# A change to a kernel

A Trainium2 kernel in raw Bass. Each change is traced through the code before it is run; then its result is given, and at the end why.

## The inputs

From the reference program:

~~~python
D_MODEL = 1024
BATCH = 1
SEQ = 512
DEPTH = 1
DEC_BATCH = 8
DEC_SEQ = 4
PAST_LEN = 2048
PAGE_SIZE = 128
CONV_W = D_MODEL // 2
CONV_K = 3
HEAD_DIM = 64
N_HEADS = (D_MODEL // 2) // HEAD_DIM
N_KV = 2
GROUP = N_HEADS // N_KV
ATT_W = N_HEADS * HEAD_DIM
KV_W = N_KV * HEAD_DIM
WINDOW = 128
Q_BLOCK = WINDOW
ATT_SCALE = HEAD_DIM ** -0.5
N_BRANCH = 2
IN_W = 3 * CONV_W + ATT_W + 2 * KV_W + N_BRANCH * D_MODEL
N_EXPERTS = 32
TOP_K = 4
D_FF = D_MODEL
SWIGLU_ALPHA = 1.702
SWIGLU_LIMIT = 7.0
MOE_BLOCK = 128
PLE_DIM = 256
RMS_EPS = 1e-5
kernel_name = "hybrid_gated_conv_swa_moe_step"
_drawn_inputs = setup_inputs
def setup_inputs(seed: int = 0) -> dict:
    key = jax.random.key(seed)
    ks = jax.random.split(key, 32)
    f32 = jnp.float32
    wb = min(WINDOW, PAST_LEN)
    nrm = lambda k, shape, s: jax.random.normal(k, shape, f32) * s
    gain = lambda k, shape: 1.0 + 0.01 * jax.random.normal(k, shape, f32)
    return {
        "x_prompt": nrm(ks[0], (BATCH, SEQ, D_MODEL), 1.0),
        "x_sample": nrm(ks[1], (DEC_BATCH, DEC_SEQ, D_MODEL), 1.0),
        "state_conv": nrm(ks[2], (DEPTH, DEC_BATCH, CONV_K - 1, CONV_W), 0.5),
        "cache_k": nrm(ks[3], (DEPTH, DEC_BATCH, wb, N_KV, HEAD_DIM), 1.0),
        "cache_v": nrm(ks[4], (DEPTH, DEC_BATCH, wb, N_KV, HEAD_DIM), 1.0),
        "p_prompt": nrm(ks[5], (DEPTH, BATCH, SEQ, PLE_DIM), 1.0),
        "p_sample": nrm(ks[6], (DEPTH, DEC_BATCH, DEC_SEQ, PLE_DIM), 1.0),
        "g_mix": gain(ks[7], (DEPTH, D_MODEL)),
        "w_in": nrm(ks[8], (DEPTH, D_MODEL, IN_W), D_MODEL ** -0.5),
        "conv_w": nrm(ks[9], (DEPTH, CONV_K, CONV_W), CONV_K ** -0.5),
        "sinks": nrm(ks[10], (DEPTH, N_HEADS), 0.5),
        "w_branch": nrm(ks[11], (DEPTH, N_BRANCH, CONV_W, D_MODEL), CONV_W ** -0.5),
        "w_out": nrm(ks[12], (DEPTH, D_MODEL, D_MODEL), D_MODEL ** -0.5),
        "g_ffn": gain(ks[13], (DEPTH, D_MODEL)),
        "w_router": nrm(ks[14], (DEPTH, D_MODEL, N_EXPERTS), D_MODEL ** -0.5),
        "b_router": nrm(ks[15], (DEPTH, N_EXPERTS), 0.01),
        "w_up": nrm(ks[16], (DEPTH, N_EXPERTS, D_MODEL, 2 * D_FF), D_MODEL ** -0.5),
        "b_up": nrm(ks[17], (DEPTH, N_EXPERTS, 2 * D_FF), 0.01),
        "w_down": nrm(ks[18], (DEPTH, N_EXPERTS, D_FF, D_MODEL), D_FF ** -0.5),
        "b_down": nrm(ks[19], (DEPTH, N_EXPERTS, D_MODEL), 0.01),
        "g_ple": gain(ks[20], (DEPTH, D_MODEL)),
        "w_ple_gate": nrm(ks[21], (DEPTH, D_MODEL, D_MODEL), D_MODEL ** -0.5),
        "w_ple": nrm(ks[22], (DEPTH, PLE_DIM, D_MODEL), PLE_DIM ** -0.5),
        "g_final": gain(ks[23], (D_MODEL,)),
    }
def setup_inputs(seed=0):
    import zlib
    import numpy as np
    out = dict(_drawn_inputs(seed))
    spreads = {}
    factors = {'b_up': 8.0, 'b_down': 8.0, 'g_ple': 200.0, 'g_final': 196.224}
    for name, (base, spread) in spreads.items():
        noise = np.random.default_rng([zlib.crc32(name.encode()), seed]).standard_normal(out[name].shape)
        drawn = base * np.exp(spread * noise) if base else spread * noise
        out[name] = __import__('jax').numpy.asarray(drawn.astype(out[name].dtype))
    for name, factor in factors.items():
        out[name] = (out[name] * factor).astype(out[name].dtype)
    return out
~~~

## The kernel

This version passes the check below. Parts that the changes do not touch are left out, as marked.

~~~python
import math
from contextlib import ExitStack
import numpy as np
import concourse.bass as bass
from concourse import mybir
F32 = mybir.dt.float32
F32R = mybir.dt.float32r
I32 = mybir.dt.int32
U32 = mybir.dt.uint32
ALU = mybir.AluOpType
ACT = mybir.ActivationFunctionType
AX_X = mybir.AxisListType.X
P = 128
D = 1024
KT = D // P
SEQ = 512
NSEQ, TDEC = 8, 4
TS = NSEQ * TDEC
# ... lines 19 to 21 left out
HALF = T // 2
QD = D // 4
RF = [P, P, P, P, P]
WF = [D, D, D, D, QD]
# ... lines 26 to 32 left out
NEXP, TOPK = 32, 4
FF = D
# ... lines 35 to 39 left out
CH = 2048
PP_ORDER = [4, 0, 1, 2, 3]
PP_BANK = [1, 4, 1, 1, 4]
# ... lines 43 to 50 left out
Z_CHUNKS = 9
PAIRS = 4
BR_CHUNKS = 3 * PAIRS
WO_CHUNKS = 4
WO_COL = [0, 2, 1, 3]
NM = Z_CHUNKS + BR_CHUNKS + WO_CHUNKS
UPC, DNC = 8, 4
BLK = UPC + DNC
PEEL = 3
MAXOVER = (T * TOPK - NEXP) // CAP
NB = NEXP + MAXOVER
ROWS_DUMP = T + P
PLE_CHUNKS = 4
def tiles_after(c):
    return 2 * (c + 1)
TB = tiles_after(Z_CHUNKS + BR_CHUNKS - 1) + NT
ROUT = 8
X_SLOT = [0, 1, 2, 2, 3]
R0S = 5
def build(nc, A, O):
    with ExitStack() as ctx:
        def sem(name):
            return ctx.enter_context(nc.semaphore(name))
        SB0 = (nc.sbuf_base + 31) // 32 * 32
        nc.alloc_sbuf_tensor("slab", [P, 212800 // 4], F32)
        def at(name, shape, dt, off):
            n = int(np.prod(shape[1:])) * 4
            assert off + n <= 212800, (name, off + n)
# ... lines 79 to 84 stand in the diff
        R0 = 12 * CB
        R1 = R0 + 2 * KT * T * 4
        R2 = R1 + 2 * KT * T * 4
        RC = R2 + 39680
        aTh = at("aTh", [P, KT, T], F32R, R0)
        aTl = at("aTl", [P, KT, T], F32R, R0 + KT * T * 4)
        yTh = at("yTh", [P, 2 * CT, T], F32R, R1)
        yTl = at("yTl", [P, 2 * CT, T], F32R, R1 + KT * T * 4)
        xin = at("xin", [P, NT, D], F32, R1)
        brow = at("brow", [NEXP, 3 * D], F32, R1 + NT * D * 4)
        bhi = at("bhi", [NEXP, 3 * D], F32R, XA)
        blo = at("blo", [NEXP, 3 * D], F32R, XB)
        ckrow = at("ckrow", [P, NSEQ, P], F32, XA + 12288)
        ksT = at("ksT", [P, NSEQ, P], F32, XB)
        vc = at("vc", [P, NSEQ, P], F32, XB + 12288)
        Ss = at("Ss", [P, 2, 160], F32, XB + 4096)
        PsT = at("PsT", [P, 2, P], F32, XB + 5376)
        PsN = at("PsN", [TS, 2, P], F32, XB + 6400)
        crow = at("crow", [18, CW], F32, XB + 7424)
        strow = at("strow", [16, CW], F32, R1 + 32768)
        S = at("S", [P, NH, 256], F32, XA)
        PT = at("PT", [P, 2 * NH, P], F32, XA + 8192)
        off = R2
        upP = at("upP", [P, CT, SEQ + 2], F32, off); off += (CT * (SEQ + 2) * 4 + 31) // 32 * 32
        upS = at("upS", [P, CT, NSEQ, TDEC + 2], F32, off); off += (CT * NSEQ * 6 * 4 + 31) // 32 * 32
        gmix = at("gmix", [P, D], F32, off)
# ... lines 111 to 126 left out
        wo_h = [wh[1], wh[2], wh[0], at("wo_h3", [P, CH], F32R, 8 * CB)]
        wo_l = [wl[1], wl[2], wl[0], at("wo_l3", [P, CH], F32R, 9 * CB)]
        hrow = at("hrow", [P, NT, D], F32, R0)
        mrow = at("mrow", [P, 2, D], F32, R1)
        gffn = at("gffn", [P, D], F32, R1 + 20480)
# ... lines 132 to 151 left out
        before = at("before", [P, NT, NEXP], F32, off); off += (NT * NEXP * 4 + 31) // 32 * 32
# ... lines 153 to 162 left out
        xg = at("xg", [P, D], F32, R2 + 13824)
# ... lines 164 to 167 left out
        yrow = at("yrow", [P, D], F32, R0 + 12288)
# ... lines 169 to 183 left out
        bd3 = at("bd3", [3 * NEXP, D], F32R, R2 + 13824)
# ... lines 185 to 188 left out
        pp = at("pp", [P, NT, D], F32, R2 + 17920)
        pl_h = at("pl_h", [P, CH], F32R, R1 + 8192)
        pl_l = at("pl_l", [P, CH], F32R, 3 * CB)
        prow = at("prow", [P, NT, PLE], F32, 2 * CB)
# ... lines 193 to 196 left out
        nTh = at("nTh", [P, 2, KT, P], F32R, 7 * CB)
        nTl = at("nTl", [P, 2, KT, P], F32R, 11 * CB)
        xnb = at("xnb", [P, 3, D], F32, R0)
        yl = at("yl", [P, D], F32R, R0 + 12288)
        yh = at("yh", [P, D], F32R, R0 + 16384)
        gfin = at("gfin", [P, D], F32, R0 + 20480)
        nS = at("nS", [P, KT, TS], F32, R0 + 24576)
        gple = at("gple", [P, D], F32, R0 + 26848)
        gpl4 = at("gpl4", [P, QD], F32, R0 + 33120)
        sqj = at("sqj", [P, D], F32, R2 + 5120)
# ... lines 207 to 212 left out
        gate_r = [at("gate_r0", [P, CH], F32, R1 + 16384), raw[4], raw[5], raw[6]]
        gate_l = [at(f"gate_l{g}", [P, CH], F32R, o) for g, o in enumerate((R1 + 16384, 4 * CB, 5 * CB, 6 * CB))]
        gate_h = [at(f"gate_h{g}", [P, CH], F32R, o) for g, o in enumerate((R1 + 8192, 8 * CB, 9 * CB, 10 * CB))]
        off = RC
        def small(name, shape, dt=F32):
            nonlocal off
            t = at(name, shape, dt, off)
            off += (int(np.prod(shape[1:])) * 4 + 31) // 32 * 32
# ... lines 221 to 260 left out
        m_dram = nc.dram_tensor("m_rows", (T, D), F32, kind="Internal").ap()
        h_dram = nc.dram_tensor("h_rows", (T, D), F32, kind="Internal").ap()
        bs_dram = nc.dram_tensor("bias_parts", (NEXP, 2, 3 * D), F32, kind="Internal").ap()
        landed = [sem(f"landed{s}") for s in range(BLK)]
        rounded = sem("rounded")
        split_done = sem("split_done")
        tiles_done = sem("tiles_done")
# ... lines 268 to 404 left out
        used = [7, 6, 6, 6] + [0] * 8
        @block.sync
        def _(sp):
            for i in range(NT):
                src = A["x_prompt"][0, P * i:P * i + P] if i < 4 else A["x_sample"].rearrange("n t d -> (n t) d")
                sp.dma_start(xin[0:ROWS[i], i, :], src).then_inc(x_in[i], 16)
                if i == 0:
                    sp.dma_start(gmix[:], A["g_mix"].broadcast_to([P, D])).then_inc(g_in, 16)
                    sp.dma_start(ident[:], A["c_ident"]).then_inc(g_in, 16)
                if i == 3:
                    sp.dma_start(raw[0][:], A["w_mix"][0]).then_inc(landed[0], 16)
            for c in range(1, RAW_MIX):
                sp.dma_start(raw[c][:], A["w_mix"][c]).then_inc(landed[c], 16)
            for t, n in ((negd, "c_negd"), (biass, "c_biass"), (sinks_s, "sink_rows"),
                         (cwT, "conv_cols"), (padr, "c_pad"), (tok1, "c_tok")):
                sp.dma_start(t[:], A[n]).then_inc(c_in, 16)
            sp.dma_start(sinkb[:], A["sinks"].broadcast_to([P, NH])).then_inc(c_in, 16)
            sp.dma_start(brow[:, 0:2 * FF], A["b_up"][0]).then_inc(br_in, 16)
            sp.dma_start(brow[:, 2 * FF:], A["b_down"][0]).then_inc(br_in, 16)
            sp.dma_start(ckrow[:], A["cache_k"][0].rearrange("n w g d -> w n (g d)")).then_inc(ck_in, 16)
            sp.dma_start(vc[:], A["cache_v"][0].rearrange("n w g d -> w n (g d)")).then_inc(vc_in, 16)
            sp.dma_start(strow[:], A["state_conv"][0].rearrange("n j c -> (n j) c")).then_inc(st_in, 16)
            for src, dst in (("cache_k", "k_sample"), ("cache_v", "v_sample")):
                sp.dma_start(O[dst][0][:, 0:WIN - TDEC].rearrange("n w g d -> n (w g d)"),
                             A[src][0][:, TDEC:].rearrange("n w g d -> n (w g d)")).then_inc(out_done, 16)
# ... lines 430 to 433 left out
            for c in range(RAW_MIX, NM):
                sp.wait_ge(split_done, c - RAW_MIX + 1)
                sp.dma_start(raw[c % RAW_MIX][:], A["w_mix"][c]).then_inc(landed[c % RAW_MIX], 16)
                if c == Z_CHUNKS + 4:
                    sp.wait_ge(crow_done, 1)
                    sp.dma_start(O["conv_prompt"][0, 0], crow[0:2, :]).then_inc(conv_out, 16)
                    sp.dma_start(O["conv_sample"][0].rearrange("n j c -> (n j) c"), crow[2:18, :]).then_inc(conv_out, 16)
                if c == 6:
                    sp.wait_ge(pre_act, 3)
                    sp.dma_start(O["k_prompt"][0, 0].rearrange("w g d -> w (g d)"), krow[:, 0, :]).then_inc(kv_out, 16)
                    sp.dma_start(O["v_prompt"][0, 0].rearrange("w g d -> w (g d)"), vrow[:, 3, :]).then_inc(kv_out, 16)
                    for n in range(NSEQ):
                        sp.dma_start(O["k_sample"][0, n, WIN - TDEC:].rearrange("w g d -> w (g d)"),
                                     krow[TDEC * n:TDEC * n + TDEC, 1, :]).then_inc(kv_out, 16)
                        sp.dma_start(O["v_sample"][0, n, WIN - TDEC:].rearrange("w g d -> w (g d)"),
                                     vrow[TDEC * n:TDEC * n + TDEC, 4, :]).then_inc(kv_out, 16)
            sp.wait_ge(tiles_done, tiles_after(Z_CHUNKS + BR_CHUNKS - 2))
            sp.dma_start(hrow[:, 0:4, :], A["x_prompt"][0].rearrange("(i p) d -> p i d", p=P)).then_inc(xr_in, 16)
            for j in range(4):
                sp.dma_start(hrow[TS * j:TS * j + TS, 4, 0:QD],
                             A["x_sample"].rearrange("n t d -> (n t) d")[:, QD * j:QD * j + QD]).then_inc(xr_in, 16)
            sp.wait_ge(tiles_done, tiles_after(Z_CHUNKS + BR_CHUNKS - 1))
            sp.dma_start(gffn[:], A["g_ffn"].broadcast_to([P, D])).then_inc(r_in, 16)
            sp.dma_start(wr[:], A["w_router"][0].rearrange("(k p) e -> p k e", p=P)).then_inc(r_in, 16)
            sp.dma_start(brt[:], A["b_router"].broadcast_to([P, NEXP])).then_inc(r_in, 16)
            sp.dma_start(gfc[:], A["g_ffn_cols"]).then_inc(r_in, 16)
            for j in range(4):
                sp.dma_start(gff4[TS * j:TS * j + TS], A["g_ffn"][:, QD * j:QD * j + QD].broadcast_to([TS, QD])).then_inc(r_in, 16)
# ... lines 462 to 488 stand in the diff
                    sp.dma_start(h_dram[rows], hrow[:, i, :]).then_inc(h_out, 16)
                else:
                    for j in range(4):
                        sp.dma_start(h_dram[rows, QD * j:QD * j + QD], hrow[TS * j:TS * j + TS, i, 0:QD]).then_inc(h_out, 16)
                sp.wait_ge(m_done, i + 1)
                if i < NT - 1:
                    sp.dma_start(m_dram[rows], mrow[:, i % 2, :]).then_inc(rows_out[i % 2], 16)
                else:
                    for j in range(4):
                        sp.dma_start(m_dram[rows, QD * j:QD * j + QD], mrow[TS * j:TS * j + TS, i % 2, 0:QD]).then_inc(rows_out[0], 16)
            sp.wait_ge(b_out, 32)
# ... lines 500 to 510 stand in the diff
                return sp.value_load(tabE[0:1, bass.ds(i, 1)], min_val=0, max_val=NEXP - 1)
            def body(i, first):
                e_cur, e_prev = expert_of(i), expert_of(i - 1)
                sp.wait_ge(tiles_done, TB + 1 if first else TB + 12 * i - 15)
# ... lines 515 to 527 stand in the diff
            sp.dma_start(gate_r[0][:], A["w_ple_chunks"][1]).then_inc(ple_in, 16)
            sp.wait_ge(tab_done, 1)
            end = sp.value_load(tabN[0:1, 0:1], min_val=NEXP, max_val=NEXP + MAXOVER)
            nb = sp.value_load(tabN[0:1, 1:2], min_val=NEXP - PEEL, max_val=NEXP + MAXOVER - PEEL) + PEEL
# ... lines 532 to 540 stand in the diff
            sp.wait_ge(scattered, 16 * nb - 16)
            sp.dma_start(gple[:], A["g_ple"].broadcast_to([P, D])).then_inc(gf_in, 16)
            sp.wait_ge(act_rows, SETS * nb)
            for i in range(2):
                sp.dma_start(hq[i][:], h_dram[P * i:P * i + P]).then_inc(x_in[i], 16)
            for g in (2, 3, 4):
                sp.dma_start(gate_r[g - 1][:], A["w_ple_chunks"][g]).then_inc(landed[g + 2], 16)
            sp.wait_ge(xh_done, nb + 1)
            for i in range(2, NT - 1):
                sp.dma_start(hq[i][:], h_dram[P * i:P * i + P]).then_inc(x_in[i], 16)
            for j in range(4):
                sp.dma_start(hq[4][TS * j:TS * j + TS], h_dram[SEQ:T, QD * j:QD * j + QD]).then_inc(x_in[4], 16)
            g_final = A["g_final"].rearrange("(a d) -> a d", a=1)
            sp.wait_ge(gsum_done, 1)
            sp.dma_start(gfin[:], g_final.broadcast_to([P, D])).then_inc(gf4_in, 16)
            for j in range(4):
                cols = slice(QD * j, QD * j + QD)
                sp.dma_start(gpl4[TS * j:TS * j + TS], A["g_ple"][:, cols].broadcast_to([TS, QD])).then_inc(gf4_in, 16)
                sp.dma_start(gfi4[TS * j:TS * j + TS], g_final[:, cols].broadcast_to([TS, QD])).then_inc(gf4_in, 16)
            for i in range(NT - 1):
                dst = O["y_prompt"][0, P * i:P * i + P]
                for hf in range(2):
                    cols = slice(512 * hf, 512 * hf + 512)
                    sp.wait_ge(o_done, 2 * i + hf + 1)
# ... lines 565 to 573 left out
        def _(pool):
# ... lines 575 to 579 left out
            def rows_from(index):
                nc.gpsimd.indirect_dma_start(xg[0:CAP], None, m_dram, bass.IndirectOffsetOnAxis(ap=index, axis=0),
                                             bounds_check=T - 1, oob_is_err=False).then_inc(gathered, 16)
            def gather(b):
                nc.gpsimd.tensor_copy(iug[:], rowi[:, bass.ds(b, 1)]).then_inc(pool_set, 1)
                pool.drain()
                rows_from(iug[0:CAP, 0:1])
            def rows_to(index):
                nc.gpsimd.indirect_dma_start(h_dram, bass.IndirectOffsetOnAxis(ap=index, axis=0), yrow[0:CAP], None,
                                             bounds_check=T - 1, oob_is_err=False, compute_op=ALU.add).then_inc(scattered, 16)
            def scatter(i):
                pool.wait_ge(y_done, i + 1)
                pool.wait_ge(y_side, i + 1)
                nc.gpsimd.tensor_copy(ius[:], rowi[:, bass.ds(i, 1)]).then_inc(pool_set, 1)
# ... lines 594 to 604 left out
            nb = pool.value_load(tabN[0:1, 1:2], min_val=NEXP - PEEL, max_val=NEXP + MAXOVER - PEEL) + PEEL
# ... lines 606 to 618 left out
            pool.wait_ge(scattered, 16 * nb - 32)
            scatter(nb - 2)
            pool.wait_ge(scattered, 16 * nb - 16)
        @block.scalar
        def _(act):
            def round_chunk(s, slot, land):
                act.wait_ge(landed[s], land)
                nc.scalar.activation(wh[slot][:], raw[s][:], ACT.Copy).then_inc(rounded, 1)
            def round_mix(c):
                if c >= SPL_MIX:
                    act.wait_ge(tiles_done, tiles_after(c - SPL_MIX))
                round_chunk(c % RAW_MIX, c % SPL_MIX, 16 * mix_uses(c))
            def round_wo(g):
                c = Z_CHUNKS + BR_CHUNKS + g
                if g == 0:
                    act.wait_ge(tiles_done, tiles_after(c - SPL_MIX))
                elif g == 1:
                    act.wait_ge(conv_out, 32)
                elif g == 2:
                    act.wait_ge(tiles_done, tiles_after(c - SPL_MIX - 1))
                else:
                    act.wait_ge(mg_l, KT)
                act.wait_ge(landed[c % RAW_MIX], 16 * mix_uses(c))
                nc.scalar.activation(wo_h[g][:], raw[c % RAW_MIX][:], ACT.Copy).then_inc(rounded, 1)
            def x_stat(i):
# ... lines 644 to 650 left out
                nc.scalar.activation(std[0:r, i:i + 1], ss[0:r, i:i + 1], ACT.Sqrt, scale=1.0 / D, bias=epsb[0:r, 0:1])\
# ... lines 652 to 672 left out
            def z_copy(n):
                act.wait_ge(tiles_done, n + 1)
                src = slot2(n % 2).rearrange("p (b n) -> p b n", b=2)[:, :, 0:HALF]
                if n < 2:
                    ins = nc.scalar.activation(kvT[:, n, :].rearrange("p (b n) -> p b n", b=2), src, ACT.Copy)
                elif n < 6:
                    nc.scalar.activation(qTh[:, n - 2, 0:HALF], src[:, 0, :], ACT.Copy)
                    nc.scalar.activation(qTh[:, n - 2, HALF:], src[:, 1, 0:SEQ - HALF], ACT.Copy)
                    ins = nc.scalar.activation(qS[:, n - 2, :], src[:, 1, SEQ - HALF:HALF], ACT.Copy)
                else:
                    c = n - 6
                    nc.scalar.activation(upP[:, c, 2:2 + HALF], src[:, 0, :], ACT.Copy)
                    nc.scalar.activation(upP[:, c, 2 + HALF:2 + SEQ], src[:, 1, 0:SEQ - HALF], ACT.Copy)
                    ins = nc.scalar.activation(upS[:, c, :, 2:6],
                                               src[:, 1, SEQ - HALF:HALF].rearrange("p (n t) -> p n t", t=TDEC), ACT.Copy)
# ... lines 688 to 765 left out
            for dp in range(PAIRS):
                c = Z_CHUNKS + 3 * dp
                for r in range(2):
                    for u in range(2):
                        act.wait_ge(tiles_done, tiles_after(c + r - 1) + u + 1)
# ... lines 771 to 775 left out
                        src = slot2(2 * r + u).rearrange("p (b n) -> p b n", b=2)[:, :, 0:HALF]
                        nc.scalar.activation(sg[:, u, r, :].rearrange("p (b n) -> p b n", b=2), src, ACT.Sigmoid)\
# ... lines 778 to 796 left out
            nc.scalar.activation(pl_h[:], raw[3][:], ACT.Copy).then_inc(pl_hi, 1)
# ... lines 798 to 801 left out
            def moe_stat(i):
# ... lines 803 to 809 left out
                if i < NT - 1:
                    nc.scalar.activation(std[:, i:i + 1], ss[:, i:i + 1], ACT.Sqrt, scale=1.0 / D, bias=epsb[:, 0:1])\
# ... lines 812 to 828 left out
            nc.scalar.activation(std[:, 4:5], ps[:, 0, 300:301], ACT.Sqrt, scale=1.0 / D, bias=epsb[:, 0:1]).then_inc(std_done, 1)
            def pp_copy(n):
                i = PP_ORDER[n]
                act.wait_ge(pp_mm, n + 1)
                src = ps[:, PP_BANK[n]:PP_BANK[n] + 2, :].rearrange("p b n -> p (b n)")
                nc.scalar.activation(pp[:, i, 0:WF[i]], src[:, 0:WF[i]], ACT.Copy).then_inc(pp_ev, 1)
# ... lines 835 to 837 left out
            def silu(i, up_done):
                act.wait_ge(tiles_done, up_done)
                act.wait_ge(act_rows, SETS * i)
                for b in range(SETS):
                    src = ps[:, b, :].rearrange("p (n t) -> p n t", t=2)[:, :, 0]
                    nc.scalar.activation(gl[:, 0, b, :], src, ACT.Silu, scale=ALPHA).then_inc(silu_done, 1)
            def y_copy(b, chunk_done):
                act.wait_ge(tiles_done, chunk_done)
                nc.scalar.activation(yrow[0:CAP, 0:SETS * LB].rearrange("p (b n) -> p b n", b=SETS), ps[0:CAP, 3:6, 0:LB], ACT.Copy,
                                     scale=gcol[0:CAP, bass.ds(b, 1)]).then_inc(y_done, 1)
            pp_copy(1)
            act.wait_ge(io_in, 32)
            nc.scalar.activation(bsel[:].rearrange("r b m -> r (b m)"), bself[:], ACT.Copy).then_inc(b_rnd, 1)
            pp_copy(2)
            pp_copy(3)
            pp_copy(4)
            act.wait_ge(rows_out[1], 32)
            act.wait_ge(rows_out[0], 96)
            silu(0, TB + 8)
            def body(i, first):
                if not first:
                    if not (isinstance(i, int) and i == 2):
                        act.wait_ge(scattered, 16 * i - 32)
                    y_copy(i - 2, TB + 12 * i - 4)
                silu(i, TB + 12 * i + 4)
            body(1, True)
            body(2, False)
            end = act.value_load(tabN[0:1, 0:1], min_val=NEXP, max_val=NEXP + MAXOVER)
            nb = act.value_load(tabN[0:1, 1:2], min_val=NEXP - PEEL, max_val=NEXP + MAXOVER - PEEL) + PEEL
            with act.Fori(PEEL, end) as i:
                body(i, False)
            def round_ple(g):
                if g == 1:
                    act.wait_ge(ple_in, 32)
                    act.wait_ge(pp_mm, NT)
                else:
                    act.wait_ge(landed[g + 2], 16 * nb + 16)
                nc.scalar.activation(gate_h[g - 1][:], gate_r[g - 1][:], ACT.Copy).then_inc(rounded, 1)
            round_ple(1)
            act.wait_ge(gsum_done, 1)
            nc.scalar.activation(gs3[:, :, 0:NEXP], gsum[:], ACT.Copy)
            nc.scalar.activation(gs3[:, :, NEXP:2 * NEXP], gsum[:], ACT.Copy).then_inc(gs_hi, 1)
            act.wait_ge(scattered, 16 * nb - 32)
            y_copy(nb - 2, TB + 12 * nb - 4)
            nc.scalar.activation(idxf[:], padi[:, bass.ds(nb - 1, 1)], ACT.Copy)
            nc.scalar.activation(gate1[:], gcol[:, bass.ds(nb - 1, 1)], ACT.Copy)
            nc.scalar.activation(gate3[CAP:P], gside[CAP:P, :, bass.ds(nb - 1, 1)].rearrange("p s b -> p (s b)"), ACT.Copy).then_inc(pick_in, 1)
            act.wait_ge(pick_in, 1)
            act.wait_ge(gs_tr, 1)
            nc.scalar.activation(gT3[:], slot2(0)[0:3 * NEXP, 0:T], ACT.Copy).then_inc(gs_ev, 1)
            act.wait_ge(tiles_done, TB + 12 * nb)
            nc.scalar.activation(yh[0:CAP, 0:2 * LB].rearrange("p (b n) -> p b n", b=2), ps[0:CAP, 3:5, 0:LB], ACT.Copy,
                                 scale=gate1[0:CAP, 0:1]).then_inc(yh_done, 1)
            nc.scalar.activation(yh[0:CAP, 2 * LB:3 * LB], ps[0:CAP, 5, 0:LB], ACT.Copy, scale=gate1[0:CAP, 0:1]).then_inc(yh_done, 1)
            act.wait_ge(yn_done, 1)
            nc.scalar.activation(yh[0:CAP, 3 * LB:], yn[0:CAP], ACT.Copy).then_inc(yh_done, 1)
            round_ple(2)
            def in_square(i):
                w = WF[i]
                act.wait_ge(h_add, i + 1)
                nc.scalar.activation(sqj[:, 0:w], hq[i][:], ACT.Square, accum_out=sst[:, 0, i:i + 1]).then_inc(sq_in, 1)
            def in_std(i):
                act.wait_ge(sq_in, i + 1)
                if i == NT - 1:
                    act.wait_ge(folded, 2)
                src = sst[:, 0, i:i + 1] if i < NT - 1 else ps[:, 7, 0:1]
                nc.scalar.activation(stdt[:, 0, i:i + 1], src, ACT.Sqrt, scale=1.0 / D, bias=epsb[:, 0:1]).then_inc(std_in, 1)
# ... lines 905 to 913 left out
            def out_std(i):
                if i < NT - 1:
                    act.wait_ge(msum, i + 1)
                    src = sst[:, 1, i:i + 1]
                else:
                    act.wait_ge(folded, 3)
                    src = ps[:, 7, 8:9]
                nc.scalar.activation(stdt[:, 1, i:i + 1], src, ACT.Sqrt, scale=1.0 / D, bias=epsb[:, 0:1]).then_inc(std_out, 1)
# ... lines 922 to 970 left out
        def _(dve):
            def split(cnt, s, slot):
                dve.wait_ge(rounded, cnt)
                nc.vector.tensor_tensor(wl[slot][:], raw[s][:], wh[slot][:].bitcast(F32), ALU.subtract)\
# ... lines 975 to 977 left out
            def split_wo(g):
                c = Z_CHUNKS + BR_CHUNKS + g
                dve.wait_ge(rounded, c + 1)
                nc.vector.tensor_tensor(wo_l[g][:], raw[c % RAW_MIX][:], wo_h[g][:].bitcast(F32), ALU.subtract)\
# ... lines 982 to 1056 left out
            def z_mult(n):
                dve.wait_ge(tiles_done, n + 1)
                src = slot2(n % 2).rearrange("p (b n) -> p b n", b=2)[:, :, 0:HALF]
                if n < 14:
                    c = n - 10
                    dve.wait_ge(zev_act, 6 + c + 1)
                    nc.vector.tensor_tensor(upP[:, c, 2:2 + HALF], src[:, 0, :], upP[:, c, 2:2 + HALF], ALU.mult)
                    nc.vector.tensor_tensor(upP[:, c, 2 + HALF:], src[:, 1, 0:SEQ - HALF], upP[:, c, 2 + HALF:], ALU.mult)
                    nc.vector.tensor_tensor(upS[:, c, :, 2:6],
                                            src[:, 1, SEQ - HALF:HALF].rearrange("p (n t) -> p n t", t=TDEC),
                                            upS[:, c, :, 2:6], ALU.mult).then_inc(zev_dve, 1)
                else:
# ... lines 1069 to 1071 left out
                    nc.vector.tensor_tensor(v, src, v, ALU.mult).then_inc(zev_dve, 1)
# ... lines 1073 to 1096 left out
            def query_low(n):
                dve.wait_ge(zev_act, n + 1)
                src = slot2(n % 2).rearrange("p (b n) -> p b n", b=2)
                nc.vector.tensor_tensor(qTl[:, n - 2, 0:HALF], src[:, 0, 0:HALF], qTh[:, n - 2, 0:HALF].bitcast(F32),
                                        ALU.subtract)
                nc.vector.tensor_tensor(qTl[:, n - 2, HALF:], src[:, 1, 0:SEQ - HALF], qTh[:, n - 2, HALF:].bitcast(F32),
# ... lines 1103 to 1184 left out
            for dp in range(PAIRS):
# ... lines 1186 to 1192 left out
                for u in range(2):
                    d = 2 * dp + u
                    dve.wait_ge(tiles_done, tiles_after(c + 1) + u + 1)
                    dve.wait_ge(sig_g, 4 * dp + 4)
                    for r in range(2):
                        src = slot2(2 * u + r).rearrange("p (b n) -> p b n", b=2)[:, :, 0:HALF]
                        v = sg[:, u, r, :].rearrange("p (b n) -> p b n", b=2)
                        nc.vector.tensor_tensor(v, src, v, ALU.mult).then_inc(mg_step, 1)
# ... lines 1201 to 1210 left out
            nc.vector.tensor_tensor(pl_l[:], raw[3][:], pl_h[:].bitcast(F32), ALU.subtract).then_inc(pl_lo, 1)
# ... lines 1212 to 1221 left out
            def add_out(i):
                w = WF[i]
                dve.wait_ge(tiles_done, TB - NT + i + 1)
# ... lines 1225 to 1236 left out
            def route(i):
# ... lines 1238 to 1250 left out
                one = oneh[:, TOPK * i:TOPK * i + TOPK, :]
                nc.vector.tensor_tensor(one, io32[:].unsqueeze(1).broadcast_to([P, TOPK, NEXP]),
# ... lines 1253 to 1255 left out
                nc.vector.tensor_reduce(mask[0:r, i, :], one[0:r].rearrange("p k e -> p e k"), AX_X, ALU.add).then_inc(r_step, 1)
# ... lines 1257 to 1362 left out
            def linear(i):
                for b in range(SETS):
                    dve.wait_ge(silu_done, SETS * i + b + 1)
                    src = ps[:, b, :].rearrange("p (n t) -> p n t", t=2)[:, :, 1]
                    nc.vector.tensor_scalar(gl[:, 1, b, :], src, LIMIT + 1.0, 1.0 - LIMIT, ALU.min, ALU.max).then_inc(lin_done, 1)
# ... lines 1368 to 1372 left out
            def side_rows(b, chunk_done):
                dve.wait_ge(tiles_done, chunk_done)
                for g in range(SETS):
                    ins = nc.vector.tensor_scalar(yrow[32 * g:32 * g + 32, SETS * LB:], ps[CAP:P, 3 + g, 0:LB],
                                                  gside[CAP:P, g, bass.ds(b, 1)], None, ALU.mult)
                ins.then_inc(y_side, 1)
            def turn_x(b, up_done):
                dve.wait_ge(gathered, 16 * b + 16)
                if up_done is not None:
                    dve.wait_ge(tiles_done, up_done)
# ... lines 1383 to 1398 left out
            turn_x(1, TB + 8)
# ... lines 1400 to 1403 left out
            def body(i, first):
                if not first:
                    if not (isinstance(i, int) and i == 2):
                        dve.wait_ge(scattered, 16 * i - 32)
                    side_rows(i - 2, TB + 12 * i - 4)
                turn_act(acT, i - 1)
                linear(i)
                turn_x(i + 1, TB + 12 * i + 4)
# ... lines 1412 to 1415 left out
            nb = dve.value_load(tabN[0:1, 1:2], min_val=NEXP - PEEL, max_val=NEXP + MAXOVER - PEEL) + PEEL
# ... lines 1417 to 1426 left out
            turn_act(acT2, nb - 1)
# ... lines 1428 to 1430 left out
            dve.wait_ge(scattered, 16 * nb - 32)
            side_rows(nb - 2, TB + 12 * nb - 4)
# ... lines 1433 to 1437 left out
            dve.wait_ge(tiles_done, TB + 12 * nb)
# ... lines 1439 to 1441 left out
            dve.wait_ge(scattered, 16 * nb - 16)
# ... lines 1443 to 1536 left out
        def _(pe):
            mmul = nc.tensor.matmul
            def three(out, ah, al, bh, bl, first, last):
                mmul(out, ah, bh, start=first, stop=False)
# ... lines 1541 to 1568 left out
            first_half(0, 1).then_inc(tiles_done, 1)
            first_half(1, 1).then_inc(tiles_done, 1)
            def project(c, slots, tiles=(0, 1), between=()):
# ... lines 1572 to 1575 left out
                for u in tiles:
# ... lines 1577 to 1588 left out
                    ins.then_inc(tiles_done, 1)
# ... lines 1590 to 1723 left out
            for dp in range(PAIRS):
# ... lines 1725 to 1735 left out
                for u in range(2):
# ... lines 1737 to 1745 left out
                    ins.then_inc(tiles_done, 1)
            def out_rows(i):
# ... lines 1748 to 1751 left out
                if i == NT - 1:
# ... lines 1753 to 1762 left out
                    ins.then_inc(tiles_done, 1)
# ... lines 1764 to 1788 left out
                ins.then_inc(tiles_done, 1)
# ... lines 1790 to 1877 left out
            def up_chunk(k):
# ... lines 1879 to 1881 left out
                for b in range(SETS):
                    for j, g, q in groups(b):
                        ins = mmul(ps[32 * j:32 * j + 32, b, :], xT[:, k, 32 * g:32 * g + 32], raw[k][:, 512 * q:512 * q + 512],
                                   start=False, stop=(k == UPC - 1))
                ins.then_inc(tiles_done, 1)
            def down_chunk(acT, c, slot):
                for k in (2 * c, 2 * c + 1):
                    for b in range(SETS):
                        for j, g, q in groups(b):
                            side = 2 * SETS
                            a = acT[:, k, 32 * g:32 * g + 32] if k < side else acT[:, 2 * g + k - side, CAP:P]
                            ins = mmul(ps[32 * j:32 * j + 32, 3 + b, 0:LB], a, raw[slot][:, D * (k % 2) + LB * q:D * (k % 2) + LB * q + LB],
                                       start=(k == 0), stop=(k == KT - 1))
                ins.then_inc(tiles_done, 1)
# ... lines 1896 to 1903 left out
            def slot_rows(tiles):
                for i in tiles:
                    r = ROWS[i]
                    pe.wait_ge(rank_hot, i + 1)
                    for k in range(TOPK):
                        n = TOPK * i + k
                        ins = mmul(ps[:, 4, 0:2 * NB], rank1[0:r, n, :], entry[0:r, n].rearrange("p c b -> p (c b)"),
                                   start=(n == 0), stop=(n == NT * TOPK - 1))
                if i == NT - 1:
                    ins.then_inc(row_mm, 1)
            project_ple(3, (1,))
            project_ple(4)
            pe.wait_ge(pp_ev, 4)
            pe.wait_ge(tab_done, 1)
            pe.wait_ge(row1_step, 2)
            for k in range(UPC):
                pe.wait_ge(landed[k], 16 * used[k] + 16)
                if k == 0:
                    pe.wait_ge(b_rnd, 2)
                    pe.wait_ge(bup_in, 32)
                    pe.wait_ge(xh_done, 1)
                up_chunk(k)
            pe.wait_ge(pp_ev, NT)
            pe.wait_ge(ent_done, 1)
# ... lines 1928 to 1934 stand in the diff
                        pe.wait_ge(xh_done, i + 1)
                    up_chunk(l)
                pe.wait_ge(ah_done, i)
                if first:
                    pe.wait_ge(row_step, 5)
                else:
# ... lines 1941 to 1947 stand in the diff
            end = pe.value_load(tabN[0:1, 0:1], min_val=NEXP, max_val=NEXP + MAXOVER)
            nb = pe.value_load(tabN[0:1, 1:2], min_val=NEXP - PEEL, max_val=NEXP + MAXOVER - PEEL) + PEEL
            with pe.Fori(PEEL, end) as i:
                body(i, False)
            pe.wait_ge(lin_done, SETS * nb)
            pe.wait_ge(xh_done, nb + 1)
            pe.wait_ge(ah_done, nb)
# ... lines 1955 to 1961 stand in the diff
                    for i in range(NT):
                        r = ROWS[i]
                        ins = nc.tensor.transpose(slot2(0)[0:3 * NEXP, P * i:P * i + r], gs3[0:r, i, :].bitcast(F32), ident[0:r, 0:r])
                    ins.then_inc(gs_tr, 1)
            def bias_rows(t):
                if t >= 2:
                    pe.wait_ge(h_add, 1 if t == 2 else t)
                if t == NT - 1:
                    for j in range(4):
                        mmul(ps[TS * j:TS * j + TS, 6, 0:QD], gT3[:, SEQ:T].bitcast(F32),
                             bd3[:, QD * j:QD * j + QD].bitcast(F32), start=True, stop=False)
                    return
                for n in range(2):
                    mmul(ps[:, 2 * BIAS_SLOT[t] + n, :], gT3[:, P * t:P * t + P], bd3[:, 512 * n:512 * n + 512], start=True, stop=False)
            def last_rows(t):
                if t == NT - 1:
                    for y in (yh, yl):
                        for j in range(4):
                            ins = mmul(ps[TS * j:TS * j + TS, 6, 0:QD], Sel[0:CAP, SEQ:T].bitcast(F32),
                                       y[0:CAP, QD * j:QD * j + QD].bitcast(F32), start=False, stop=(y is yl))
                    ins.then_inc(bd_mm, 1)
                    return
                for n in range(2):
# ... lines 1985 to 2040 left out
                            last_rows(i + 2)
            pe.wait_ge(gs_ev, 1)
            pe.wait_ge(bd_in, 48)
            pe.wait_ge(picked, 1)
            bias_rows(0)
            bias_rows(1)
            last_rows(0)
            last_rows(1)
            n_turn(0)
            for i in range(NT):
                gates_of(i)
                if i == 2:
                    pe.wait_ge(sq_in, NT)
                    fold_sums(sst[:, 0, 4:5], ps[:, 7, 0:1])
            pe.wait_ge(sq_out, 9)
            fold_sums(ss[:, 4:5], ps[:, 7, 8:9])
OUTS = {
    "y_prompt": (1, SEQ, D), "y_sample": (NSEQ, TDEC, D), "conv_prompt": (1, 1, 2, CW), "conv_sample": (1, NSEQ, 2, CW),
    "k_prompt": (1, 1, WIN, NKV, HD), "v_prompt": (1, 1, WIN, NKV, HD),
    "k_sample": (1, NSEQ, WIN, NKV, HD), "v_sample": (1, NSEQ, WIN, NKV, HD),
}
def kernel(**inputs):
    import concourse.bacc as bacc
    from concourse.bass_utils import run_bass_kernel_spmd
# ... lines 2065 to 2071 stand in the diff
    rng = np.arange(256)
    cols = [k0 + rng] + [q0 + head[:256], q0 + head[256:]] + [b + rng for b in (CW, CW + 256, 2 * CW, 2 * CW + 256, 0, 256)]
    def chunk(w, c):
        return w[:, c].reshape(KT, P, 256).transpose(1, 0, 2).reshape(P, CH)
    mix = [chunk(w_in, c) for c in cols]
    for dp in range(PAIRS):
        mix += [chunk(w_in, g0 + D * r + 256 * dp + rng) for r in range(2)]
        mix.append(chunk(np.concatenate([w_br[0], w_br[1][head]]), 256 * dp + rng))
    mix += [chunk(w_out, 256 * g + rng) for g in WO_COL]
    arrays["w_mix"] = np.ascontiguousarray(np.stack(mix))
# ... lines 2082 to 2089 stand in the diff
    arrays |= constants()
    nc = bacc.Bacc("TRN2", target_bir_lowering=False, num_devices=1)
    A = {n: nc.dram_tensor(n, v.shape, mybir.dt.from_np(v.dtype), kind="ExternalInput").ap() for n, v in arrays.items()}
    O = {n: nc.dram_tensor(n, s, F32, kind="ExternalOutput").ap() for n, s in OUTS.items()}
    build(nc, A, O)
    r = run_bass_kernel_spmd(nc, [arrays], core_ids=[0])
    return tuple(r.results[0][n] for n in OUTS)
def constants():
    f = np.float32
    p, c = np.arange(P)[:, None], np.arange(256)[None, :]
    dist = p + WIN - c
    negd = np.where((dist >= 0) & (dist < WIN), -dist, -1e30)
    s4, h, t = p[:, 0] // 32, p[:, 0] % 32 // TDEC, p[:, 0] % TDEC
    slope = np.array(SLOPE)[h] / SCALE
    bias = np.full((P, 2, 160), -1e30)
    for a in range(2):
        for j in range(WIN):
            bias[:, a, j] = np.where(j > t, -(WIN + t - j) * slope, -1e30)
        for n in range(NSEQ):
            for u in range(TDEC):
                bias[:, a, WIN + TDEC * n + u] = np.where((4 * a + s4 == n) & (u <= t), -(t - u) * slope, -1e30)
    tok = np.repeat(P * np.arange(NT)[None, :] + p + 1, TOPK, 1)
    code = np.zeros((P, 5))
    code[:, 0] = p[:, 0] % NEXP
    code[:, 1] = CAP * (p[:, 0] // NEXP + 1)
    code[:, 2] = np.where(p[:, 0] < NEXP, CAP * LAPS, 1e9)
    code[:, 3] = p[:, 0] + NEXP + 1
    code[:, 4] = p[:, 0] + LAPS * NEXP + 1
    bsel = np.zeros((8, SETS, P))
# ... lines 2119 to 2121 left out
    out = {
        "c_fold": np.tile(np.eye(TS), (4, 1)),
        "c_ident": np.eye(P), "c_negd": negd, "c_biass": bias, "c_tok": tok, "c_code": code,
        "c_tri": p < np.arange(P)[None, :], "c_ones": np.ones((P, P)),
        "c_pad": T + 1 + p, "c_bsel": bsel.reshape(8, SETS * P),
        "c_io16": np.broadcast_to(np.arange(MAXOVER), (P, MAXOVER)), "c_io32": np.broadcast_to(np.arange(NEXP), (P, NEXP)),
        "c_iota": np.broadcast_to(np.arange(P), (P, P)),
    }
    return {k: np.ascontiguousarray(v.astype(f)) for k, v in out.items()}
~~~

## The check

Each version is built for the chip and then run in the instruction-level simulator with its race detector on. The run must end, and the outputs must be finite and agree with the reference within bounds. A version can fail by a data race, a semaphore race, a deadlock, NaN or inf, wrong values, a read of memory that it has not written, or a refusal by the build. The simulator fills memory that was never written with NaN and refuses most reads of bytes that still belong to an earlier tile.

## Change 1, to the kernel above

~~~diff
--- before.py
+++ after.py
@@ -79,6 +79,7 @@
             return nc.alloc_sbuf_tensor_at(name, shape, dt, offset=SB0 + off)
         CB = CH * 4
         raw = [at(f"raw{s}", [P, CH], F32, s * CB) for s in range(BLK)]
+        pair = [at(f"pair{s}", [P, 2 * CH], F32, 2 * s * CB) for s in range(BLK // 2)]
         wh = [at(f"wh{s}", [P, CH], F32R, (4 + s if s < 2 else 10) * CB) for s in range(3)]
         wl = [at(f"wl{s}", [P, CH], F32R, (6 + s if s < 2 else 11) * CB) for s in range(3)]
         XA, XB = 8 * CB, 10 * CB
@@ -462,27 +463,29 @@
             sp.dma_start(fold[:], A["c_fold"]).then_inc(r_in, 16)
             for t, n in ((tri, "c_tri"), (ones, "c_ones"), (code, "c_code"), (io16, "c_io16"), (io32, "c_io32")):
                 sp.dma_start(t[:], A[n]).then_inc(rc_in, 16)
-            w_up = A["w_up"][0].rearrange("e (k p) n -> e k p n", p=P)
-            w_dn = A["w_down_rows"]
+            w_up = A["w_up_pairs"]
+            w_dn = A["w_down_pairs"]
+            def one(w, e, l):
+                return w[e, l // 2][:, CH * (l % 2):CH * (l % 2) + CH]
             sp.wait_ge(split_done, 22)
-            sp.dma_start(raw[1][:], w_up[0, 1]).then_inc(landed[1], 16)
+            sp.dma_start(raw[1][:], one(w_up, 0, 1)).then_inc(landed[1], 16)
             sp.wait_ge(split_done, 23)
             sp.dma_start(prow[:, 0:4, :], A["p_prompt"][0, 0].rearrange("(i p) d -> p i d", p=P)).then_inc(p_in, 16)
             sp.dma_start(prow[0:TS, 4, :], A["p_sample"][0].rearrange("n t d -> (n t) d")).then_inc(p_in, 16)
             sp.wait_ge(split_done, 24)
             sp.dma_start(raw[3][:], A["w_ple_chunks"][0]).then_inc(ple_in, 16)
             sp.wait_ge(split_done, NM)
-            sp.dma_start(raw[0][:], w_up[0, 0]).then_inc(landed[0], 16)
+            sp.dma_start(raw[0][:], one(w_up, 0, 0)).then_inc(landed[0], 16)
             for i in range(NT):
                 if i == 1:
                     sp.wait_ge(tr_done, NT + 1)
-                    sp.dma_start(raw[2][:], w_up[0, 2]).then_inc(landed[2], 16)
+                    sp.dma_start(raw[2][:], one(w_up, 0, 2)).then_inc(landed[2], 16)
                 if i == NT - 1:
                     sp.wait_ge(tiles_done, TB)
                     sp.dma_start(iota[:], A["c_iota"]).then_inc(io_in, 16)
                     sp.dma_start(bself[:], A["c_bsel"]).then_inc(io_in, 16)
                     for m in (4, 5):
-                        sp.dma_start(raw[m][:], w_up[0, m]).then_inc(landed[m], 16)
+                        sp.dma_start(raw[m][:], one(w_up, 0, m)).then_inc(landed[m], 16)
                 rows = slice(P * i, P * i + ROWS[i])
                 sp.wait_ge(wo_ev, i + 1)
                 if i < NT - 1:
@@ -500,11 +503,11 @@
             for j in range(2):
                 sp.dma_start(bup[4 * j:4 * j + 4].bitcast(F32), bs_dram[0, j, 0:2 * FF].rearrange("(q n) -> q n", n=512)).then_inc(bup_in, 16)
             for m in (6, 7):
-                sp.dma_start(raw[m][:], w_up[0, m]).then_inc(landed[m], 16)
+                sp.dma_start(raw[m][:], one(w_up, 0, m)).then_inc(landed[m], 16)
             for c in range(DNC):
-                sp.dma_start(raw[UPC + c][:], w_dn[0, c]).then_inc(landed[UPC + c], 16)
+                sp.dma_start(raw[UPC + c][:], one(w_dn, 0, c)).then_inc(landed[UPC + c], 16)
             sp.wait_ge(pp_mm, NT)
-            sp.dma_start(raw[3][:], w_up[0, 3]).then_inc(landed[3], 16)
+            sp.dma_start(raw[3][:], one(w_up, 0, 3)).then_inc(landed[3], 16)
             def expert_of(i):
                 if isinstance(i, int):
                     return i
@@ -515,13 +518,13 @@
                 for j in range(2):
                     sp.dma_start(bup[4 * j:4 * j + 4].bitcast(F32),
                                  bs_dram[bass.ds(e_cur, 1), j, 0:2 * FF].rearrange("e (q n) -> (e q) n", n=512)).then_inc(bup_in, 16)
-                for l in range(UPC if first else BLK):
-                    sp.wait_ge(tiles_done, TB + l + 1 if first else TB + 12 * i - 16 + l + 1)
+                for l in range(0, UPC if first else BLK, 2):
+                    sp.wait_ge(tiles_done, TB + l + 2 if first else TB + 12 * i - 16 + l + 2)
                     if l < UPC:
-                        src = w_up[bass.ds(e_cur, 1), l].rearrange("e p n -> (e p) n")
+                        src = w_up[bass.ds(e_cur, 1), l // 2].rearrange("e p n -> (e p) n")
                     else:
-                        src = w_dn[bass.ds(e_prev, 1), l - UPC].rearrange("e p n -> (e p) n")
-                    sp.dma_start(raw[l][:], src).then_inc(landed[l], 16)
+                        src = w_dn[bass.ds(e_prev, 1), (l - UPC) // 2].rearrange("e p n -> (e p) n")
+                    sp.dma_start(pair[l // 2][:], src).then_inc(landed[l], 16)
             body(1, True)
             body(2, False)
             sp.wait_ge(b_rnd, 2)
@@ -532,9 +535,9 @@
             with sp.Fori(PEEL, end) as i:
                 body(i, False)
             e_prev = sp.value_load(tabE[0:1, bass.ds(nb - 1, 1)], min_val=0, max_val=NEXP - 1)
-            for l in range(DNC):
-                sp.wait_ge(tiles_done, TB + 12 * nb - 16 + l + 1)
-                sp.dma_start(raw[l][:], w_dn[bass.ds(e_prev, 1), l].rearrange("e p n -> (e p) n")).then_inc(landed[l], 16)
+            for l in range(0, DNC, 2):
+                sp.wait_ge(tiles_done, TB + 12 * nb - 16 + l + 2)
+                sp.dma_start(pair[l // 2][:], w_dn[bass.ds(e_prev, 1), l // 2].rearrange("e p n -> (e p) n")).then_inc(landed[l], 16)
             sp.wait_ge(xh_done, nb + 1)
             for g in range(3):
                 sp.dma_start(bd3[NEXP * g:NEXP * g + NEXP].bitcast(F32), bs_dram[:, g % 2, 2 * FF:]).then_inc(bd_in, 16)
@@ -1928,7 +1931,8 @@
             slot_rows(range(NT))
             def body(i, first):
                 for l in range(UPC):
-                    pe.wait_ge(landed[l], 16 * used[l] + 16 * i + 16)
+                    if l % 2 == 0:
+                        pe.wait_ge(landed[l], 16 * used[l] + 16 * i + 16)
                     if l == 0:
                         pe.wait_ge(bup_in, 32 * i + 32)
                         pe.wait_ge(lin_done, SETS * i)
@@ -1941,7 +1945,8 @@
                     pe.wait_ge(y_done, i - 1)
                     pe.wait_ge(y_side, i - 1)
                 for c in range(DNC):
-                    pe.wait_ge(landed[UPC + c], 16 * i)
+                    if first or c % 2 == 0:
+                        pe.wait_ge(landed[UPC + c], 16 * i)
                     down_chunk(acT, c, UPC + c)
             body(1, True)
             body(2, False)
@@ -1955,7 +1960,8 @@
             pe.wait_ge(y_done, nb - 1)
             pe.wait_ge(y_side, nb - 1)
             for c in range(DNC):
-                pe.wait_ge(landed[c], 16 * used[c] + 16 * nb + 16)
+                if c % 2 == 0:
+                    pe.wait_ge(landed[c], 16 * used[c] + 16 * nb + 16)
                 down_chunk(acT2, c, c)
                 if c == 1:
                     pe.wait_ge(gs_lo, 1)
@@ -2065,7 +2071,7 @@
     a = {k: np.asarray(v) for k, v in inputs.items()}
     arrays = {k: np.ascontiguousarray(a[k]) for k in (
         "x_prompt", "x_sample", "state_conv", "cache_k", "cache_v", "p_prompt", "p_sample", "sinks", "g_ffn",
-        "g_mix", "g_ple", "w_router", "b_router", "w_up", "b_up", "b_down", "g_final")}
+        "g_mix", "g_ple", "w_router", "b_router", "b_up", "b_down", "g_final")}
     w_in, w_br, w_out = a["w_in"][0], a["w_branch"][0], a["w_out"][0]
     head = np.arange(NH * HD).reshape(NKV, GRP, HD).transpose(1, 0, 2).reshape(-1)
     q0, k0, g0 = 3 * CW, 3 * CW + NH * HD, 3 * CW + NH * HD + 2 * NKV * HD
@@ -2082,8 +2088,10 @@
     ple = [a["w_ple"][0].reshape(2, P, D).transpose(1, 0, 2).reshape(P, CH)]
     ple += [chunk(a["w_ple_gate"][0], 256 * g + rng) for g in range(4)]
     arrays["w_ple_chunks"] = np.ascontiguousarray(np.stack(ple))
-    arrays["w_down_rows"] = np.ascontiguousarray(
-        a["w_down"][0].reshape(NEXP, DNC, 2, P, D).transpose(0, 1, 3, 2, 4).reshape(NEXP, DNC, P, CH))
+    arrays["w_up_pairs"] = np.ascontiguousarray(
+        a["w_up"][0].reshape(NEXP, UPC // 2, 2, P, CH).transpose(0, 1, 3, 2, 4).reshape(NEXP, UPC // 2, P, 2 * CH))
+    arrays["w_down_pairs"] = np.ascontiguousarray(
+        a["w_down"][0].reshape(NEXP, DNC // 2, 4, P, D).transpose(0, 1, 3, 2, 4).reshape(NEXP, DNC // 2, P, 2 * CH))
     arrays["g_ffn_cols"] = np.ascontiguousarray(a["g_ffn"][0].reshape(KT, P).T)
     arrays["conv_cols"] = np.ascontiguousarray(a["conv_w"][0].reshape(3, CT, P).transpose(2, 0, 1))
     arrays["sink_rows"] = np.ascontiguousarray(np.tile(np.repeat(a["sinks"][0], TDEC), 4)[:, None])
~~~

### Trace

1. The hunks in order, without judgement.
- Slab: `pair[s]`, shape [P, 2*CH], at byte 2*s*CB, six views over `raw[0..11]`.
- SP peel: `w_up` and `w_dn` become the pair arrays, and `one(w, e, l)` picks half of a pair row. Expert 0 still goes chunk by chunk into `raw[m]`, with +16 on each `landed[m]`.
- SP `body`: step 2, wait raised to `l + 2`, one DMA into `pair[l // 2]`, +16 on `landed[l]` for even l only.
- SP epilogue: the last down weights go into `pair[0]` and `pair[1]`, with `landed[0]` and `landed[2]`.
- PE: up waits only at even l; down waits at even c, or at all c when `first`; epilogue waits at even c.
- Host: `w_up` leaves `arrays`; `w_up_pairs` and `w_down_pairs` come in.

2. Are the views the right bytes? CB = 2048*4 = 8192. `pair[0]` covers bytes 0 to 16383, which are `raw[0]` and `raw[1]`. `pair[5]` covers bytes 81920 to 98303, which are `raw[10]` and `raw[11]`. The end equals R0 = 12*CB, so nothing spills into `aTh`, and the aliases need no new space.

3. Does the host layout match?
- Up: each expert's 1024 rows become (4, 2, 128, 2048), transposed to (4, 128, 2, 2048) and flattened to rows of 4096. Half l%2 of pair l//2 is rows 128l to 128l+127, as the old `"e (k p) n -> e k p n"` gave.
- Down: (2, 4, 128, 1024) becomes (2, 128, 4096). Pair 0 holds k = 0, 1, 2, 3 at 1024 columns each, so its first half is chunk 0 (k = 0, 1) and its second is chunk 1. `down_chunk` reads `D * (k % 2)` inside a 2048-column slot, which agrees.
- `one` is used with constant expert 0 and slices columns inside the pair; the shape is [128, 2048]. The later `one` in `route` is another function's local.

4. Can a pair DMA overwrite a chunk still being read? Expert 0's up chunks raise `tiles_done` to TB+8. In `body(1)`, l = 0 waits for TB+2, after chunks 0 and 1; l = 6 waits for TB+8. PE's `body(1)` raises the count through up to TB+16 and through down to TB+20. In `body(2)`, l = 0 waits for TB+24-16+2 = TB+10, both `raw[0]` and `raw[1]` read; l = 8 waits for TB+18, down chunks 0 and 1 read; l = 10 waits for TB+20. For a middle trip i = 10, l = 8 waits for TB+114; block 9's up ends at TB+112, so that is its second down chunk. At the epilogue, l = 0 waits for TB+12nb-14, the second up chunk of block nb-1. The `l + 2` covers both halves each time.

5. Does waiting only on the even semaphore cover the odd half on PE? One DMA fills both halves, and the Trainium skill's DMA page says the full 16 means all of its data landed. For peel chunks the PE still waits on every `landed[k]`, and with `first` on every `landed[8 + c]`.

6. Do PE's counts hold? With `used = [7, 6, 6, 6] + [0] * 8`:
- `landed[0]`: 7 uses, expert 0, then one per block. At i = 1 the wait is 112+32 = 144 and the increments are 112+16+16 = 144. At i = 2 it is 160, matched.
- `landed[8]`: 16 from the peel, 32 after `body(2)`; PE's `body(2)` waits for 16*2.
- Epilogue c = 2: 16*6 + 16*nb + 16. The 6 earlier uses and the up loads give 96 + 16*nb, and the last down pair the final 16.
All even slots keep the old count.

7. Does the new wait order form a cycle? In block i, SP's up pair 0 needs block i-1's second up chunk, whose own load was issued in SP's previous trip. Its down pair at l = 8 needs block i-1's second down chunk, whose weights also came earlier (the peel for block 1). PE's down of `e_prev` in block i follows its ups. No cycle appears within the expert loop.

8. Who else waits on odd `landed`? After the even-only change, `landed[1]`, `[3]`, `[5]`, `[7]`, `[9]` and `[11]` get nothing from the pair loads after the peel. ACT's `round_ple` is untouched:
`act.wait_ge(landed[g + 2], 16 * nb + 16)`.
SP feeds it with `sp.dma_start(gate_r[g - 1][:], A["w_ple_chunks"][g]).then_inc(landed[g + 2], 16)` for g = 2, 3, 4, that is `landed[4]`, `[5]` and `[6]`.

9. The counts, with nb at its minimum: `min_val=NEXP - PEEL` plus PEEL gives 32, so the wait is for 528.
- g = 2, `landed[4]`: 16 peel + 31 pair loads of 16 + 16 gate = 528. Met.
- g = 4, `landed[6]`: the same, 528. Met.
- g = 3, `landed[5]`: 16 peel (`for m in (4, 5)`), none from the pairs, 16 from the gate load. Total 32.
Could the mixing phase add to it? `used[5]` is 0, and the four non-zero entries of `used` sum to 25 = NM, so that phase uses slots 0 to 3 only. Even with those, 528 could not be reached. A larger nb raises the demand further.

10. Is `round_ple(3)` really called? The printed ACT code calls `round_ple(1)` and `round_ple(2)`; further ACT lines are left out. The function's `else` arm is written for several g, SP loads three chunks for it, and `gate_h` has four entries, `gate_h[2]` at 9*CB being filled only through it in printed code. The call for g = 3 is almost certainly in the unprinted part, and no hunk changes its wait.

11. What does the stall stop? ACT's queue is in order, so everything behind it, the remaining gate work and `out_std` for the output rows, never runs. SP then sits at `sp.wait_ge(o_done, ...)`. No wrong data is consumed first: ACT waits for too much, not too little.

12. Is anything met earlier? The gate load into `raw[5]` is issued after `act_rows` reaches SETS*nb, so the last up chunks have been consumed and its overwrite of the pair's odd half is ordered through PE. Steps 4 to 6 leave the expert loop clean. The forecast is that the loop over experts runs correctly, and the run then hangs at the wait for gate chunk 3, with `landed[5]` at 32 against at least 528. This holds on every schedule; the only reserve is the unprinted call site.

Verdict before the run: it deadlocks (chance of passing: 3 in 100).

### Result

The version read memory that it had not written, or went out of bounds.

~~~text
RuntimeError: Attempt to read data for sbuf tensor raw0_49 (id: 7) accessed memory that's potentially conflicting with
  - pair0_61 (line 79, 
~~~

## Why change 1 failed

Another version passed the same check. Against the failing version:

~~~diff
--- before.py
+++ after.py
@@ -78,8 +78,9 @@
             assert off + n <= 212800, (name, off + n)
             return nc.alloc_sbuf_tensor_at(name, shape, dt, offset=SB0 + off)
         CB = CH * 4
-        raw = [at(f"raw{s}", [P, CH], F32, s * CB) for s in range(BLK)]
-        pair = [at(f"pair{s}", [P, 2 * CH], F32, 2 * s * CB) for s in range(BLK // 2)]
+        ring = at("ring", [P, BLK * CH], F32, 0)
+        raw = [ring[:, CH * s:CH * s + CH] for s in range(BLK)]
+        pair = [ring[:, 2 * CH * s:2 * CH * s + 2 * CH] for s in range(BLK // 2)]
         wh = [at(f"wh{s}", [P, CH], F32R, (4 + s if s < 2 else 10) * CB) for s in range(3)]
         wl = [at(f"wl{s}", [P, CH], F32R, (6 + s if s < 2 else 11) * CB) for s in range(3)]
         XA, XB = 8 * CB, 10 * CB
@@ -874,7 +875,7 @@
                     act.wait_ge(ple_in, 32)
                     act.wait_ge(pp_mm, NT)
                 else:
-                    act.wait_ge(landed[g + 2], 16 * nb + 16)
+                    act.wait_ge(landed[g + 2], 32 if g == 3 else 16 * nb + 16)
                 nc.scalar.activation(gate_h[g - 1][:], gate_r[g - 1][:], ACT.Copy).then_inc(rounded, 1)
             round_ple(1)
             act.wait_ge(gsum_done, 1)
~~~

The expert loop now writes bytes under one tensor's name and reads them under another's. SP's `body` loads with `sp.dma_start(pair[l // 2][:], src)`, while `up_chunk` still reads `raw[k][:, 512 * q:512 * q + 512]`. Both names were separate allocations over the same bytes: `pair[0]` covers bytes 0 to 16383, `raw[0]` bytes 0 to 8191.

Expert 0 goes in through `raw[m]` and is read as `raw`. `body(1, True)` then writes `pair[0]`, which takes those bytes over, and the next read of `raw[0]` is refused. That read is likely PE's first `up_chunk(l)` in `body(1, True)`; the message names the two tensors, not the instruction. The deciding rule comes from the check's own text, which refuses most reads of bytes that still belong to an earlier tile, and from the message. Before the change the same reads passed because SP filled `raw[l]` under its own name.

The repair allocates a single `ring` and makes `raw` and `pair` slices of it, so writer and reader share one tensor. For this failure only the checker objects: addresses and layout agree, and PE waits on `landed[l]` for the full 16 of the one DMA, which per the Trainium skill's DMA page means all its data landed. This cures the bookkeeping; the bytes were right already.

The trace in hindsight. Step 2 is true of the addresses but stopped short at "so nothing spills into `aTh`, and the aliases need no new space". It checked addresses only and assumed that two names over one range are interchangeable. The check says most reads of bytes that still belong to an earlier tile are refused, and `dma_start(pair[l // 2][:]` against `raw[k][:, ...]` shows writer and reader under different names.

Step 5 asked only whether data had landed. Step 12's "leave the expert loop clean" is therefore false, and so are its forecast that "the loop over experts runs correctly" before the hang and the verdict "it deadlocks".

Steps 8 and 9 still stand as a second, later fault: `landed[5]` gets 16 from the peel and 16 from the gate load, 32 against at least 528. This hang is not run, since the refusal comes first. On a chip it would be a real stall if `round_ple(3)` is called as expected. The passing version does not have it: it waits for `32 if g == 3`, exactly that sum.

To carry over. When a change adds a second allocation over existing SBUF bytes, check that each read uses the name of the tensor that last wrote them, or make both names slices of one tensor. When a merged DMA drops increments on a semaphore, recount every remaining wait on it.
